# A change to a kernel

A Trainium2 kernel in Tile. Each change is traced through the code before it is run; then its result is given, and at the end why.

## The inputs

From the reference program:

~~~python
D_MODEL = 1024
BATCH = 1
SEQ = 1024
DEPTH = 1
HG_HEADS = 4
HG_DK = 128
HG_DV = 128
HG_CHUNK = 64
HG_QK_WIDTH = HG_HEADS * HG_DK
HG_V_WIDTH = HG_HEADS * HG_DV
ATT_Q_HEADS = 8
ATT_KV_HEADS = 2
ATT_GROUP = ATT_Q_HEADS // ATT_KV_HEADS
ATT_HEAD_DIM = 64
ATT_Q_WIDTH = ATT_Q_HEADS * ATT_HEAD_DIM
ATT_KV_WIDTH = ATT_KV_HEADS * ATT_HEAD_DIM
WINDOW = 128
ATT_BLOCK = 128
PROJ_SIZES = (HG_QK_WIDTH, HG_QK_WIDTH, HG_V_WIDTH, HG_V_WIDTH,
              ATT_Q_WIDTH, ATT_KV_WIDTH, ATT_KV_WIDTH, D_MODEL, D_MODEL)
PROJ_WIDTH = sum(PROJ_SIZES)
N_GROUPS = 4
EXPERTS_PER_GROUP = 8
N_EXPERTS = N_GROUPS * EXPERTS_PER_GROUP
TOP_K_IN_GROUP = 2
D_EXPERT = 512
MOE_BLOCK = 256
DN_ALPHA = (2.0 * DEPTH) ** 0.25
DN_BETA = (8.0 * DEPTH) ** -0.25
LN_EPS = 1e-5
RMS_EPS = 1e-6
NEG_INF = -1e30
kernel_name = "hybrid_hgrn2_swa_hiermoe_deepnorm"
_drawn_inputs = setup_inputs
def setup_inputs(seed: int = 0) -> dict:
    key = jax.random.key(seed)
    ks = jax.random.split(key, 20)
    n = jax.random.normal
    f32 = jnp.float32
    L = DEPTH
    return {
        "x": n(ks[0], (BATCH, SEQ, D_MODEL), f32),
        "lb_logits": 0.1 * n(ks[1], (DEPTH + 1, HG_QK_WIDTH), f32),
        "w_in": n(ks[2], (L, D_MODEL, PROJ_WIDTH), f32) * D_MODEL ** -0.5,
        "hg_norm_w": 1.0 + 0.02 * n(ks[3], (L, HG_DV), f32),
        "sinks": 0.5 * n(ks[4], (L, ATT_Q_HEADS), f32),
        "w_branch_a": n(ks[5], (L, HG_V_WIDTH, D_MODEL), f32) * HG_V_WIDTH ** -0.5,
        "w_branch_b": n(ks[6], (L, ATT_Q_WIDTH, D_MODEL), f32) * ATT_Q_WIDTH ** -0.5,
        "w_out": n(ks[7], (L, D_MODEL, D_MODEL), f32) * (D_MODEL ** -0.5 * DN_BETA),
        "ln1_g": 1.0 + 0.02 * n(ks[8], (L, D_MODEL), f32),
        "ln1_b": 0.02 * n(ks[9], (L, D_MODEL), f32),
        "router_group_w": n(ks[10], (L, D_MODEL, N_GROUPS), f32) * D_MODEL ** -0.5,
        "router_group_b": 0.01 * n(ks[11], (L, N_GROUPS), f32),
        "router_expert_w": n(ks[12], (L, D_MODEL, N_EXPERTS), f32) * D_MODEL ** -0.5,
        "router_expert_b": 0.01 * n(ks[13], (L, N_EXPERTS), f32),
        "w_exp_gate": n(ks[14], (L, N_EXPERTS, D_MODEL, D_EXPERT), f32) * D_MODEL ** -0.5,
        "w_exp_up": n(ks[15], (L, N_EXPERTS, D_MODEL, D_EXPERT), f32) * D_MODEL ** -0.5,
        "w_exp_down": n(ks[16], (L, N_EXPERTS, D_EXPERT, D_MODEL), f32) * (D_EXPERT ** -0.5 * DN_BETA),
        "ln2_g": 1.0 + 0.02 * n(ks[17], (L, D_MODEL), f32),
        "ln2_b": 0.02 * n(ks[18], (L, D_MODEL), f32),
    }
def setup_inputs(seed=0):
    import zlib
    import numpy as np
    out = dict(_drawn_inputs(seed))
    spreads = {}
    factors = {'lb_logits': 7.395,
     'hg_norm_w': 22.478,
     'sinks': 19.7,
     'router_group_b': 25.445,
     'router_expert_b': 5.706,
     'ln2_g': 8.265,
     'ln2_b': 8.349}
    for name, (base, spread) in spreads.items():
        noise = np.random.default_rng([zlib.crc32(name.encode()), seed]).standard_normal(out[name].shape)
        drawn = base * np.exp(spread * noise) if base else spread * noise
        out[name] = __import__('jax').numpy.asarray(drawn.astype(out[name].dtype))
    for name, factor in factors.items():
        out[name] = (out[name] * factor).astype(out[name].dtype)
    return out
~~~

## The kernel

This version passes the check below. Parts that the changes do not touch are left out, as marked.

~~~python
import numpy as np
import concourse.bass as bass
import concourse.tile as tile
from concourse import mybir
F32 = mybir.dt.float32
F32R = mybir.dt.float32r
I32 = mybir.dt.int32
AF = mybir.ActivationFunctionType
ALU = mybir.AluOpType
AX = mybir.AxisListType
PSUM = bass.MemoryType.PSUM
DRAM = bass.MemoryType.DRAM
T = 1024
D = 1024
# ... lines 15 to 22 left out
def constants():
    r = np.arange(128)[:, None]
    c = np.arange(128)[None, :]
    parts = {}
    parts["ident"] = (r == c)
    parts["le"] = (r <= c)
    parts["lt"] = (r < c)
    parts["gt"] = (r > c)
    parts["ones"] = np.ones((128, 128))
    parts["slot"] = np.tile(np.arange(128)[None, :], (128, 1))
    parts["low"] = np.tile(np.arange(32)[None, :] - 64, (128, 1))
    parts["group"] = np.tile(np.arange(32)[None, :] // 8 - 64, (128, 1))
    parts["tok"] = np.arange(8)[None, :] * 128 + r
    for h in LEVELS[2:]:
        parts[f"lev{h}"] = (r // (2 * h) == c // (2 * h)) & (r % (2 * h) < h) & (c % (2 * h) >= h)
    slope = 2.0 ** -(np.arange(8) + 1.0)
    dist = np.mod(r - c, 128)
    parts["alibi"] = np.concatenate([-slope[2 * i + par] * dist for par in range(2) for i in range(4)], axis=1)
    where, at, arrays = {}, 0, []
    for k, a in parts.items():
        a = np.asarray(a, np.float32)
        where[k] = (at, at + a.shape[1])
        at += a.shape[1]
        arrays.append(a)
    return np.ascontiguousarray(np.concatenate(arrays, axis=1)), where
CONST, WHERE = constants()
# ... lines 49 to 55 stand in the diff
    LA = 3
    def __init__(self, tc, aps):
        self.tc, self.nc, self.a = tc, tc.nc, aps
        self.prev_state = None
    def dump(self, name, ap):
        if "dbg_" + name in self.a:
            self.nc.sync.dma_start(self.a["dbg_" + name], ap)
    def tile(self, shape, dt, tag, bufs, name=None):
        name = name or tag
        if tag in self.S2:
            tag, bufs = "s2", self.n2
        pool = self.base if tag in ("q4", "st2", "base") else self.sb
        if tag == "base":
            tag = name
        return pool.tile(list(shape), dt, name=name, tag=tag, bufs=bufs)
    def q4(self, shape, dt=F32, name="q4"):
        return self.tile(shape, dt, "q4", self.NQ, name)
    def st2(self, shape=(128, 512)):
        return self.tile(shape, F32, "st2", 4)
    def bank(self, tag, shape=(128, 512)):
        return self.ps.tile(list(shape), F32, name=tag, tag=tag, bufs=self.banks[tag])
    def split(self, hi, lo, src):
        self.nc.scalar.copy(hi, src)
        self.nc.vector.tensor_sub(lo, src, hi.bitcast(F32))
# ... lines 80 to 84 left out
    def c(self, name):
        lo, hi = WHERE[name]
        return self.const[:, lo:hi]
# ... lines 88 to 92 left out
    def x4(self, shape=(128, D), dt=F32, name="x4"):
        return self.tile(shape, dt, "x4", self.NX, name)
# ... lines 95 to 113 left out
    def setup_more(self):
# ... lines 115 to 120 left out
        nc.sync.dma_start(self.sink, a["sinks"].partition_broadcast(128))
        self.negc = self.tile([128, 1], F32, "negc", 1)
        nc.vector.memset(self.negc, NEG)
    def load_x(self, half):
        nc = self.nc
        xs = []
        for i in range(4):
# ... lines 128 to 130 left out
            xs.append(t)
        return xs
    def transpose_x(self, half, xs):
# ... lines 134 to 136 left out
        self.xh.append(h)
        self.xl.append(l)
        for tp in range(2):
            for j in range(4):
                ps = self.bank("mm", (128, 2, 256))
                for k in range(2):
                    for i in range(2):
                        nc.tensor.transpose(ps[:, k, i * 128:i * 128 + 128],
                                            xs[2 * tp + i][:, (2 * j + k) * 128:(2 * j + k + 1) * 128], self.c("ident"))
                s = slice(tp * 256, tp * 256 + 256)
                self.split(h[j][:, :, s], l[j][:, :, s], ps)
    def xT(self, k, t0, n):
        half, o = t0 // 512, t0 % 512
        return self.xh[half][k // 2][:, k % 2, o:o + n], self.xl[half][k // 2][:, k % 2, o:o + n]
    def wload(self, c0):
        raws = []
        for q in range(2):
            raw = self.q4([128, 4, 256], name=f"wr{c0}")
            self.nc.sync.dma_start(raw, self.a["w_in"].rearrange("(k p) c -> p k c", p=128)[:, 4 * q:4 * q + 4, c0:c0 + 256])
            raws.append(raw)
        return raws
    def wsplit(self, raws):
        out = []
        for raw in raws:
            h = self.q4([128, 4, 256], F32R, "wh")
            l = self.q4([128, 4, 256], F32R, "wl")
            self.split(h, l, raw)
            out.append((h, l))
        return out
    def proj_T(self, w, ct, half):
        ps = self.bank("mm")
        s = slice(ct * 128, ct * 128 + 128)
        for k in range(8):
            h, l = w[k // 4]
            xh, xl = self.xT(k, half * 512, 512)
# ... lines 172 to 174 left out
    def proj_t(self, w, pair):
        ps = self.bank("mm", (128, 2, 256))
        for i in range(2):
            for k in range(8):
                h, l = w[k // 4]
                xh, xl = self.xT(k, (2 * pair + i) * 128, 128)
# ... lines 181 to 184 left out
    def run(gen):
        while True:
            try:
                next(gen)
# ... lines 189 to 191 left out
    def weave(main, filler, total, start=0.0):
        fed, t = 0.0, 0.0
        for i, fn in enumerate(main):
            while t is not None and fed < start + i * (total - start) / len(main):
                t = next(filler, None)
                fed += t or 0.0
            fn()
        while t is not None:
            t = next(filler, None)
    def att_proj(self):
# ... lines 202 to 204 left out
        raw = self.wload(2048)
        x1 = self.load_x(1)
# ... lines 207 to 210 left out
        w = self.wsplit(raw)
# ... lines 212 to 218 left out
        self.transpose_x(1, x1)
# ... lines 220 to 230 left out
        for half in range(2):
# ... lines 232 to 237 left out
            vts.append(vt)
        for half, vt in enumerate(vts):
            tp = self.bank("pa", (128, 4, 128))
            for i in range(4):
                nc.tensor.transpose(tp[:, i], vt[:, i * 128:i * 128 + 128], self.c("ident"))
            nc.vector.tensor_copy(self.av[:, 4 * half:4 * half + 4, :, 0:64], tp.rearrange("p i (g d) -> p i g d", g=2))
    def attention(self):
        nc = self.nc
        lo, hi = slice(0, 64), slice(64, 128)
        V = {}
# ... lines 248 to 264 left out
        def scores(n, g):
            qs = V["qs", n]
            cs, pv = n % 2, 1 - n % 2
            sc = self.bank("sc", (128, 4, 2, 128))
# ... lines 269 to 275 left out
            mask = self.c("lt").bitcast(I32)[:, None, :]
            if n:
                for b in range(2):
                    nc.vector.copy_predicated(s[:, 2 * b:2 * b + 2], mask.to_broadcast([128, 2, 128]), sc[:, 2 * b:2 * b + 2, pv])
            else:
                nc.vector.copy_predicated(s, mask.to_broadcast([128, 4, 128]), self.negc[:, :, None].to_broadcast([128, 4, 128]))
# ... lines 282 to 285 left out
            nc.vector.tensor_reduce(m, s, axis=AX.X, op=ALU.max)
# ... lines 287 to 289 left out
            nm = self.tile([128, 4], F32, "anm", 2)
            nc.vector.tensor_scalar(nm, m, -1.0, None, op0=ALU.mult)
            nc.scalar.activation(sk, sk, AF.Exp)
            for i in range(4):
                nc.scalar.activation(s[:, i], s[:, i], AF.Exp, bias=nm[:, i:i + 1])
            V["s", n, g] = s, sk
        def turn(n, g):
            s, _ = V["s", n, g]
            pt = self.bank("pa", (128, 4, 128))
            for i in range(4):
                nc.tensor.transpose(pt[:, i], s[:, i], self.c("ident"))
            pc = self.tile([128, 4, 128], F32, "apc", 2)
            nc.vector.tensor_mul(pc, pt, self.c("le")[:, None, :].to_broadcast([128, 4, 128]))
            pp = None
            if n:
                pp = self.tile([128, 4, 128], F32, "app", 2)
                nc.vector.tensor_mul(pp, pt, self.c("gt")[:, None, :].to_broadcast([128, 4, 128]))
            V["p", n, g] = pc, pp
        def values(n, g):
            _, sk = V.pop(("s", n, g))
            pc, pp = V.pop(("p", n, g))
            o_ps = self.bank("pa", (128, 4, 65))
# ... lines 312 to 315 left out
            den = self.tile([128, 4, 1], F32, "ad", 2)
            nc.vector.tensor_add(den, o_ps[:, :, 64:65], sk[:, :, None])
            nc.vector.reciprocal(den, den)
            nc.vector.tensor_mul(V["ob", n][:, g::2], o_ps[:, :, 0:64], den.to_broadcast([128, 4, 64]))
        def out(n):
            self.out_T(V.pop(("ob", n)).rearrange("p h d -> p (h d)"), self.obd, n, "pa")
        prep(0)
        groups = []
        for n in range(8):
            for g in range(2):
                at = 8 * n + 4 * g
                groups += [(at, lambda n=n, g=g: scores(n, g)), (at + 5.5, lambda n=n, g=g: turn(n, g)),
                           (at + 10.6, lambda n=n, g=g: values(n, g))]
            groups.append((8 * n + 18.7, lambda n=n: out(n)))
        return [fn for _, fn in sorted(groups, key=lambda t: t[0])]
    def out_T(self, src, dst, n, tag):
        nc = self.nc
        ps = self.bank(tag, (128, 4, 128))
        for k in range(4):
            nc.tensor.transpose(ps[:, k], src[:, k * 128:k * 128 + 128], self.c("ident"))
# ... lines 336 to 338 left out
    def hg_consts(self):
# ... lines 340 to 344 left out
        nc.vector.tensor_sub(l, l, m[:, None, :].to_broadcast([128, 2, 4]))
        nc.scalar.activation(l, l, AF.Exp)
        nc.vector.tensor_add(m, l[:, 0], l[:, 1])
        nc.vector.reciprocal(m, m)
# ... lines 349 to 351 left out
        nc.vector.tensor_scalar(self.om, self.lb, -1.0, 1.0, op0=ALU.mult, op1=ALU.add)
        self.nw = self.tile([128, 128], F32, "base", 1, "nw")
        nc.sync.dma_start(self.nw, a["norm_w"].partition_broadcast(128))
    def stream(self):
# ... lines 356 to 358 left out
        raws = [self.wload(cols.pop(0)), self.wload(cols.pop(0))]
        w = self.wsplit(raws.pop(0))
        for p in plan:
            if p is None:
# ... lines 363 to 365 left out
            yield next(gen)
            w = self.wsplit(raws.pop(0)) if raws else None
            if cols:
                raws.append(self.wload(cols.pop(0)))
# ... lines 370 to 372 left out
    def forget(self, c0, w):
        nc = self.nc
        for half in range(2):
            for ct in range(2):
# ... lines 377 to 381 left out
                nc.scalar.activation(e, e, AF.Ln, bias=1.0)
                nc.scalar.activation(e, e, AF.Exp, scale=-1.0)
                nc.vector.tensor_scalar(e, e, self.om[:, hd:hd + 1], self.lb[:, hd:hd + 1], op0=ALU.mult, op1=ALU.add)
                lf = self.st2()
                nc.scalar.activation(lf, e, AF.Ln)
                nc.vector.tensor_scalar(e, e, -1.0, 1.0, op0=ALU.mult, op1=ALU.add)
# ... lines 388 to 401 left out
    def gate(self, c0, w):
        for pair in range(4):
# ... lines 404 to 406 left out
            self.nc.vector.tensor_mul(ev, ev, self.nw[:, None, :].to_broadcast([128, 4, 128]))
            self.nc.sync.dma_start(self.token_rows(self.hg, pair, c0 - 1536), e)
    def branch_gate(self, c0, w):
        nc = self.nc
        for ct in range(2):
            for half in range(2):
# ... lines 413 to 415 left out
                nc.vector.tensor_scalar(e, e, 0.5, 0.5, op0=ALU.mult, op1=ALU.add)
                nc.sync.dma_start(self.gated[(c0 - 2816) // 128 + ct, :, half * 512:half * 512 + 512], e)
    def silu(self, ps, shape):
# ... lines 419 to 421 left out
        nc.vector.tensor_scalar(e, e, 0.5, 0.5, op0=ALU.mult, op1=ALU.add)
        nc.vector.tensor_mul(e, e, ps)
        return e
    def hgrn(self):
        nc = self.nc
        mm = nc.tensor.matmul
        V = {}
# ... lines 429 to 431 left out
        def mask(name):
            m = self.c("ident") if name == 0 else lev[:, WHERE[f"lev{name}"][0] - lo:WHERE[f"lev{name}"][1] - lo]
            return m.bitcast(I32)[:, None, :].to_broadcast([128, 4, 128])
        def load(n):
            t0 = slice(n * 128, n * 128 + 128)
            for nm, src in (("hl", self.hl[:, :, t0]), ("hk", self.hk[:, :, t0]), ("hq", self.hq[:, :, t0]),
                            ("hv", self.hv[t0].rearrange("p (h k) -> p h k", h=4)),
                            ("hg", self.hg[t0].rearrange("p (h k) -> p h k", h=4))):
                V[nm, n] = self.tile([128, 4, 128], F32, nm, 2)
                nc.sync.dma_start(V[nm, n], src)
# ... lines 442 to 444 left out
        def diag(n):
            pp = self.bank("pb", (128, 4, 128))
# ... lines 447 to 449 left out
        def prep_level(n, h):
# ... lines 451 to 456 left out
            ref = bv[:, :, 0, h - 1:h].to_broadcast([128, ns, h])
# ... lines 458 to 467 left out
        def level(n, h):
            e, st = V.pop(("e", n, h)), V["st", n]
            pp = self.bank("pb", (128, 4, 128))
# ... lines 471 to 485 left out
        def prep_decay(n):
            b = V["hl", n]
            kdT = self.tile([128, 4, 128], F32, "hkT", 1)
            for hd in range(4):
                nc.scalar.activation(kdT[:, hd], b[:, hd], AF.Exp, scale=-1.0, bias=b[:, hd, 127:128])
# ... lines 491 to 497 left out
        def decay(n):
            kdT, _, _ = V["d", n]
            kp = self.bank("pb", (128, 4, 128))
            for hd in range(4):
                nc.tensor.transpose(kp[:, hd], kdT[:, hd], self.c("ident"))
# ... lines 503 to 505 left out
        def state(n):
            kd, v, ebl = V.pop(("kd", n)), V["hv", n], V["d", n][2]
            sp = self.bank("pb", (128, 4, 128))
# ... lines 509 to 513 left out
            else:
                for hd in range(4):
                    nc.vector.scalar_tensor_tensor(S[:, hd], V["S", n - 1][:, hd], ebl[:, hd:hd + 1], sp[:, hd],
                                                   op0=ALU.mult, op1=ALU.add)
            V["S", n] = S
        def output(n):
            st, v, qb, gt = V.pop(("st", n)), V["hv", n], V["d", n][1], V["hg", n]
            op = self.bank("pb", (128, 4, 128))
# ... lines 522 to 528 left out
            nc.vector.tensor_reduce(ss, sq, axis=AX.X, op=ALU.add)
            self.rsqrt(ss, 1.0 / 128, RMS_EPS)
            o = self.tile([128, 4, 128], F32, "ho", 2)
            for hd in range(4):
                nc.vector.scalar_tensor_tensor(o[:, hd], op[:, hd], ss[:, hd:hd + 1], gt[:, hd], op0=ALU.mult, op1=ALU.mult)
            V["o", n] = o
        def out(n):
            self.out_T(V.pop(("o", n)).rearrange("p h d -> p (h d)"), self.oad, n, "pb")
        none = lambda: None
        groups = []
        for n in range(8):
            at = 11 * n
            groups.append((at, lambda n=n: prep_diag(n), lambda n=n: diag(n)))
            for i, h in enumerate(reversed(LEVELS)):
# ... lines 543 to 545 left out
                groups.append((at + 1 + i, pre, lambda n=n, h=h: level(n, h)))
            groups.append((at + 8, lambda n=n: prep_decay(n), lambda n=n: decay(n)))
            groups.append((at + 10.5, none, lambda n=n: state(n)))
            groups.append((at + 9.6, none, lambda n=n: output(n)))
            groups.append((at + 13.5, none, lambda n=n: out(n)))
# ... lines 551 to 553 left out
        for _, pre, _ in groups[:ahead]:
            pre()
        def group(i):
# ... lines 557 to 559 left out
        return [lambda i=i: group(i) for i in range(len(groups))]
    def rsqrt(self, ap, scale, eps):
        nc = self.nc
        nc.vector.tensor_scalar(ap, ap, scale, eps, op0=ALU.mult, op1=ALU.add)
        nc.gpsimd.tensor_tensor(ap, ap, self.mhalf[:, 0:ap.shape[1]], op=ALU.pow)
    def mixing_loads(self):
        nc = self.nc
        self.stages = {}
        self.wab, self.ot, self.gates = {}, {}, {}
        wv = [self.a[nm].rearrange("(k p) c -> p k c", p=128) for nm in ("w_a", "w_b")]
        def load_wab(b, jt):
            raw = self.q4([128, 2, 4, 128], name="wab")
            for i in range(2):
                nc.sync.dma_start(raw[:, i], wv[i][:, :, jt * 128:jt * 128 + 128])
            self.at(b + 1, lambda: self.halves(self.wab, jt, raw))
        def load_o(b, half, nm, j):
            raw = self.q4([128, 2, 512], name=f"o{nm}")
            d = self.obd if nm == "b" else self.oad
            nc.sync.dma_start(raw, d.rearrange("k p t -> p k t")[:, 2 * j:2 * j + 2, half * 512:half * 512 + 512])
            self.at(b + 1, lambda: self.halves(self.ot, (nm, j), raw))
        def load_gates(half, jt):
            self.gates[jt] = []
            for b in range(2):
                g = self.st2()
# ... lines 584 to 591 stand in the diff
        dst[key] = h, l
    def mixing_start(self):
        load_wab, load_o, load_gates = self.loads = self.mixing_loads()
        def first():
            for j in range(4):
                load_o(-2, 0, "ba"[j // 2], j % 2)
        def second():
            for fn in self.stages.pop(-1):
                fn()
            for jt in range(2):
                load_wab(-2, jt)
        def third():
            for fn in self.stages.pop(-1):
                fn()
        return first, second, third
    def mixing(self):
        nc = self.nc
        g1 = self.bcast("ln1_g", "x4")
# ... lines 610 to 617 stand in the diff
        self.eid = self.tile([128, 8, 2], F32, "eid", 1)
        self.wt = self.tile([128, 8, 2], F32, "wt", 1)
        wov = self.a["w_out"].rearrange("(k p) c -> p k c", p=128)
        wo, xr, mg, u, before = {}, {}, {}, {}, {}
        wab, ot, gates, stages, halves = self.wab, self.ot, self.gates, self.stages, self.halves
        load_wab, load_o, load_gates = self.loads
        def at(d, b, fn):
            d.setdefault(b, []).append(fn)
        def load_wo(b, p):
# ... lines 627 to 633 stand in the diff
        def branch(half, jt):
            pss = []
            h, l = wab.pop(jt)
            for b, nm in enumerate("ab"):
                ps = self.bank("mm")
                for k in range(4):
                    oh, ol = ot[nm, k // 2]
                    self.mm3(ps, h[:, b, k], l[:, b, k], oh[:, k % 2], ol[:, k % 2], k == 0, k == 3)
                pss.append(ps)
            if jt % 2 == 0:
                mg[jt // 2] = self.q4([128, 2, 512], F32R, "mh"), self.q4([128, 2, 512], F32R, "ml")
            def post():
                ga, gb = gates.pop(jt)
                nc.vector.tensor_mul(ga, ga, pss[0])
                nc.vector.tensor_mul(gb, gb, pss[1])
                nc.vector.tensor_add(ga, ga, gb)
                mh, ml = mg[jt // 2]
                self.split(mh[:, jt % 2], ml[:, jt % 2], ga)
            return post
        def project(b, i, c):
            ps = self.bank("mm")
            s = slice((i % 4) * 128, (i % 4) * 128 + 128)
            for k in range(8):
                h, l = mg[k // 2]
                wh, wl = wo[4 * c + k // 2]
                self.mm3(ps, h[:, k % 2, s], l[:, k % 2, s], wh[:, k % 2], wl[:, k % 2], k == 0, k == 7)
            if c == 0:
                u[i] = self.x4(name="u"), self.tile([128, 2, 6], F32, "lst", 2)
            def post():
                t, st = u[i]
                cs = slice(c * 512, c * 512 + 512)
                nc.vector.scalar_tensor_tensor(t[:, cs], xr[i][:, cs], ALPHA, ps, op0=ALU.mult, op1=ALU.add)
# ... lines 666 to 672 stand in the diff
                cs = slice(c * 512, c * 512 + 512)
# ... lines 674 to 685 stand in the diff
            for jt in range(8):
                main.append(lambda b, half=half, jt=jt: branch(half, jt))
                if (half, jt) not in ((0, 0), (0, 1)):
                    at(before, b0 + jt - 2, lambda b, jt=jt: load_wab(b, jt))
                if (half, jt) != (0, 0):
                    at(before, b0 + jt - 1, lambda b, half=half, jt=jt: load_gates(half, jt))
            for i in range(4 * half, 4 * half + 4):
                bi = b0 + 8 + 2 * (i % 4)
                for c in range(2):
                    main.append(lambda b, i=i, c=c: project(b, i, c))
                at(before, bi - 1, lambda b, i=i: load_xr(i))
        for p in range(8):
            at(before, p, lambda b, p=p: load_wo(b, p))
        for j in range(4):
            at(before, 9 + j, lambda b, j=j: load_o(b, 1, "ba"[j // 2], j % 2))
        self.first_pieces()
        for b in range(24, 31):
            for _ in range(2 if b % 2 else 1):
                at(before, b, lambda b: self.fetch())
        load_gates(0, 0)
        b = 0
        while b < len(main) or stages:
            for fn in before.pop(b, []):
                fn(b)
            post = main[b](b) if b < len(main) else None
            due = stages.get(b, [])
            while due:
                due.pop(0)()
            stages.pop(b, None)
            if post:
                post()
            b += 1
            if b >= 31:
                for _ in range(4):
                    self.fetch(True)
    def stats(self, st, eps):
        nc = self.nc
        mv = self.tile([128, 2], F32, "lmv", 2)
        nc.vector.bn_aggr(mv, st)
        self.rsqrt(mv[:, 1:2], 1.0, eps)
        nm = self.tile([128, 1], F32, "lnm", 2)
        nc.vector.scalar_tensor_tensor(nm, mv[:, 0:1], -1.0, mv[:, 1:2], op0=ALU.mult, op1=ALU.mult)
        return mv, nm
    def bcast(self, name, tag):
# ... lines 730 to 822 stand in the diff
        self.tw = self.tile([128, 32], F32, "base", 1, "tw")
        nc.vector.tensor_copy(self.tw, self.table[:, 64:96])
        self.xg = [self.x4(name=f"xg{i}") for i in range(2)]
        for t in self.xg:
            nc.gpsimd.memset(t, 0.0)
        for e in range(2):
            self.gather(e)
        cn = self.bank("pa", (128, 32))
        nc.tensor.matmul(cn, self.c("ones"), self.asum, start=True, stop=True)
        mx = self.tile([128, 1], F32, "cmx", 1)
        nc.vector.tensor_reduce(mx, cn, axis=AX.X, op=ALU.max)
        self.most = self.tile([128, 1], I32, "base", 1, "cmi")
        nc.vector.tensor_copy(self.most, mx)
    def indices(self, table, tag):
        nc = self.nc
        gf = self.tile([128, 32], F32, "base", 1, "gf" + tag)
        nc.vector.tensor_scalar(gf, table[:, 0:32], -FAR, FAR, op0=ALU.mult, op1=ALU.add)
        nc.vector.tensor_add(gf, gf, table[:, 32:64])
        gi = self.tile([128, 32], I32, "base", 1, "gi" + tag)
        nc.vector.tensor_copy(gi, gf)
        return gf, gi
    def gather(self, e):
        if e < NE:
            self.nc.gpsimd.indirect_dma_start(self.xg[e % 2], None, self.x1d, bass.IndirectOffsetOnAxis(ap=self.gi[:, e:e + 1], axis=0),
                                              bounds_check=T - 1, oob_is_err=False)
    def accumulate(self, idx, y):
        self.nc.gpsimd.indirect_dma_start(self.zd, bass.IndirectOffsetOnAxis(ap=idx, axis=0), y, None,
                                          bounds_check=T - 1, oob_is_err=False, compute_op=ALU.add)
# ... lines 851 to 864 left out
    def fetch(self, first=False):
        n = len(self.fetched)
        if n >= len(self.pieces) or first and n >= self.NRAW:
# ... lines 868 to 878 left out
        self.fetched.append(ins)
# ... lines 880 to 884 left out
    def turn_x(self, e):
# ... lines 886 to 890 left out
        for j in range(2):
            ps = self.bank("pb", (128, 4, 128))
            for k in range(4):
                nc.tensor.transpose(ps[:, k], x[:, (4 * j + k) * 128:(4 * j + k + 1) * 128], self.c("ident"))
            pss.append(ps)
        def post():
            xh = self.x4([128, 8, 128], F32R, "xh")
            xl = self.x4([128, 8, 128], F32R, "xl")
            for j, ps in enumerate(pss):
# ... lines 900 to 903 left out
    def turn_h(self, e):
        nc = self.nc
        hh = self.V.pop(("h", e))
        ps = self.bank("pb", (128, 4, 128))
        for k in range(4):
            nc.tensor.transpose(ps[:, k], hh[:, k * 128:k * 128 + 128], self.c("ident"))
        def post():
            th = self.tile([128, 4, 128], F32R, "hth", 2)
            tl = self.tile([128, 4, 128], F32R, "htl", 2)
# ... lines 913 to 915 left out
    def piece(self, e, m, k):
        nc = self.nc
        h, l = self.V.pop(("w", e, m, k))
        if m == "w_d":
            th, tl = self.V["hT", e]
            if k == 0:
                self.V["d", e] = self.bank("mm"), self.bank("mm")
            for c, ps in enumerate(self.V["d", e]):
# ... lines 924 to 926 left out
        if k == 0:
            self.V[m, e] = self.bank("mm")
# ... lines 929 to 934 left out
        def post():
            if m == "w_g":
                hh = self.tile([128, 512], F32, "hh", 2)
                nc.scalar.activation(hh, ps, AF.Silu)
                self.V["h", e] = hh
            else:
                hh = self.V["h", e]
                nc.vector.tensor_mul(hh, hh, ps)
        return post
    def result(self, e):
        nc = self.nc
        last = e >= NE - 2
        y = self.x4(name="y")
        if last:
            yh, yl = self.q4([128, D], F32R, "yh"), self.q4([128, D], F32R, "yl")
            self.late.append((yh, yl))
        for j, ps in enumerate(self.V.pop(("d", e))):
# ... lines 952 to 955 left out
        if not last:
            self.accumulate(self.gi[:, e:e + 1], y)
    def halve(self, i):
# ... lines 959 to 961 left out
        raw = self.raws.pop(i)
        h = self.q4(raw.shape, F32R, name="eh")
        l = self.q4(raw.shape, F32R, name="el")
        self.split(h, l, raw)
        self.V["w", e, m, k] = h, l
    def moe(self):
        self.late, self.V = [], {}
# ... lines 969 to 973 left out
        def turn(i, fn):
            posts.setdefault(i + 1, []).append(fn())
        at = {p: i for i, p in enumerate(self.pieces)}
        turns = {3: [lambda: self.turn_x(1)]}
        for e in range(NE):
            g = at[e, "w_u", 3] + (4 if e != NE - 1 else 1)
            if e == NE - 2:
                g = at[e, "w_u", 3] + 3
            turns.setdefault(g, []).append(lambda e=e: self.turn_h(e))
            if e + 2 < NE:
                turns.setdefault(at[e, "w_d", 1], []).append(lambda e=e: self.turn_x(e + 2))
        for i in range(n):
            self.halve(i + self.LA)
            for fn in posts.pop(i, []):
                fn()
            for fn in turns.pop(i, []):
                turn(i, fn)
                if i == at[NE - 1, "w_d", 0]:
                    for fn in posts.pop(i + 1):
                        fn()
            post = self.piece(*self.pieces[i])
            if post:
                posts.setdefault(i + 1 + (i < n - 8), []).append(post)
# ... lines 997 to 1001 left out
        for k in sorted(posts):
            for fn in posts[k]:
                fn()
        self.final()
    def last_places(self):
# ... lines 1007 to 1010 left out
        for j in range(2):
            oh = self.q4([128, T], F32R, "oh")
            nc.vector.tensor_scalar(oh, it, self.gf[:, NE - 2 + j:NE - 1 + j], None, op0=ALU.is_equal)
            self.places.append(oh)
    def load_z(self):
        self.zs = []
        for i in range(8):
            z = self.q4([128, D], name="z")
            self.nc.sync.dma_start(z, self.zd[i * 128:i * 128 + 128, :])
            self.zs.append(z)
        self.g2 = self.bcast("ln2_g", "x4")
        self.b2 = self.bcast("ln2_b", "x4")
    def final(self):
        nc = self.nc
        V = {}
        def add(i):
            st = self.tile([128, 2, 6], F32, "lst", 2)
            z = self.zs[i]
            for n in range(2):
                c = slice(512 * n, 512 * n + 512)
                ps = self.bank("mm")
                for j, (yh, yl) in enumerate(self.late):
# ... lines 1033 to 1038 left out
        def norm(i):
            mv, nm = V[i]
            z = self.zs[i]
            for n in range(2):
                c = slice(512 * n, 512 * n + 512)
                nc.scalar.activation(z[:, c], z[:, c], AF.Identity, bias=nm, scale=mv[:, 1:2])
            c0, c1 = slice(0, 512), slice(512, 1024)
            nc.gpsimd.tensor_mul(z[:, c0], z[:, c0], self.g2[:, c0])
            nc.vector.tensor_mul(z[:, c1], z[:, c1], self.g2[:, c1])
            nc.vector.tensor_add(z[:, c1], z[:, c1], self.b2[:, c1])
            nc.vector.tensor_add(z[:, c0], z[:, c0], self.b2[:, c0])
            nc.sync.dma_start(self.a["out"][i * 128:i * 128 + 128, :], z)
        add(0)
        for i in range(8):
            if i + 1 < 8:
                add(i + 1)
            norm(i)
# ... lines 1056 to 1063 left out
    def next_places(self):
        nc, vec = self.nc, self.nc.vector
        vec.tensor_scalar(self.rank, self.rank, -128.0, None, op0=ALU.add)
        tab = self.bank("tb", (128, 96))
        for i in range(8):
            for j in range(2):
                pay = self.small((3, 32), "opay", 1)
                vec.tensor_scalar(pay[:, 0], self.c("low"), self.eid[:, i, j:j + 1], None, op0=ALU.is_equal)
                vec.tensor_scalar(pay[:, 1], pay[:, 0], self.c("tok")[:, i:i + 1], None, op0=ALU.mult)
                vec.tensor_scalar(pay[:, 2], pay[:, 0], self.wt[:, i, j:j + 1], None, op0=ALU.mult)
                at = self.small(128, "oat", 1)
                vec.tensor_scalar(at, self.c("slot"), self.rank[:, i, j:j + 1], None, op0=ALU.is_equal)
                nc.tensor.matmul(tab, at, pay.rearrange("p c e -> p (c e)"), start=i + j == 0, stop=i == 7 and j == 1)
        gf, _ = self.indices(tab, "o")
        out = self.small(64, "otab", 1)
        vec.tensor_copy(out[:, 0:32], gf)
        vec.tensor_copy(out[:, 32:64], tab[:, 64:96])
        nc.sync.dma_start(self.tab, out)
    def more(self, e):
# ... lines 1083 to 1085 left out
        ix = self.tile([128, 1], I32, "oix", 1)
        nc.vector.tensor_copy(ix, tb[:, 0])
        x = self.x4()
        nc.vector.memset(x, 0.0)
        nc.gpsimd.indirect_dma_start(x, None, self.x1d, bass.IndirectOffsetOnAxis(ap=ix, axis=0),
                                     bounds_check=T - 1, oob_is_err=False)
        xT = self.x4([128, 8, 128])
        for j in range(2):
            ps = self.bank("pb", (128, 4, 128))
            for k in range(4):
                nc.tensor.transpose(ps[:, k], x[:, (4 * j + k) * 128:(4 * j + k + 1) * 128], self.c("ident"))
            nc.scalar.copy(xT[:, 4 * j:4 * j + 4], ps)
        out = []
        for nm in ("w_g", "w_u"):
            ps = self.bank("mm")
            wv = self.a[nm][bass.ds(e, 1)].rearrange("o (k p) c -> p (o k) c", p=128)
            for k in range(8):
                w = self.st2()
                nc.sync.dma_start(w, wv[:, k])
                nc.tensor.matmul(ps, xT[:, k], w, start=k == 0, stop=k == 7)
            out.append(ps)
        hh = self.tile([128, 512], F32, "hh", 2)
        nc.scalar.activation(hh, out[0], AF.Silu)
        nc.vector.tensor_mul(hh, hh, out[1])
        ps = self.bank("pb", (128, 4, 128))
        for k in range(4):
            nc.tensor.transpose(ps[:, k], hh[:, k * 128:k * 128 + 128], self.c("ident"))
        hT = self.tile([128, 4, 128], F32, "rxT", 2)
        nc.scalar.copy(hT, ps)
        y = self.x4()
        wv = self.a["w_d"][bass.ds(e, 1)].rearrange("o (k p) c -> p (o k) c", p=128)
        for j in range(2):
            ps = self.bank("mm")
# ... lines 1119 to 1123 left out
        self.accumulate(ix, y)
    def build(self):
        pool = self.tc.tile_pool
        with pool(name="base", bufs=1) as self.base, pool(name="dr", bufs=1, space=DRAM) as self.dr:
            self.setup()
            self.n2 = 15
            self.banks = {"mm": 3, "sc": 1, "pa": 3}
            with pool(name="sb1", bufs=1, reuse_waits="tile") as self.sb, \
                    pool(name="ps1", bufs=1, space=PSUM, reuse_waits="tile") as self.ps, self.pe_order():
# ... lines 1133 to 1139 left out
            with pool(name="sb2", bufs=1, reuse_waits="tile") as self.sb, \
                    pool(name="ps2", bufs=1, space=PSUM, reuse_waits="tile") as self.ps, self.pe_order():
                groups = self.hgrn()
                for n, fn in zip((16, 11, 7), self.mixing_start()):
                    groups.insert(len(groups) - n, fn)
# ... lines 1145 to 1147 left out
            self.banks = {"mm": 4, "pa": 1, "tb": 1, "pb": 2}
            with pool(name="ps3", bufs=1, space=PSUM, reuse_waits="tile") as self.ps, \
                    pool(name="sb3", bufs=1, reuse_waits="tile") as self.sb:
# ... lines 1151 to 1153 left out
                self.dump("x1", self.x1d)
# ... lines 1155 to 1159 left out
def arrays(inputs):
    f = {k: np.ascontiguousarray(v) for k, v in inputs.items()}
    return {
# ... lines 1163 to 1172 left out
        "w_r": np.concatenate([f["router_group_w"][0], f["router_expert_w"][0]], axis=1),
        "b_r": np.concatenate([f["router_group_b"][0], f["router_expert_b"][0]]),
# ... lines 1175 to 1192 left out
~~~

## The check

Each version is built for the chip and then run in the instruction-level simulator with its race detector on. The run must end, and the outputs must be finite and agree with the reference within bounds. A version can fail by a data race, a semaphore race, a deadlock, NaN or inf, wrong values, a read of memory that it has not written, or a refusal by the build. The simulator fills memory that was never written with NaN and refuses most reads of bytes that still belong to an earlier tile. Tile gives a tile its slot at its first write; tiles of one tag take their slots in the order in which the code first writes them, while other ready work may be reordered; a deadlock over slots is found when the kernel is built. The race detector takes semaphore waits and drains, with what follows from them, as order. Queue order serves between TensorE's matmuls and transposes, except in the row-tile case below; on another engine it does not order a compute instruction's write after an earlier compute instruction's read, whatever the distance. It also counts as data races, when nothing orders them, two engines on one PSUM bank and 32-partition quadrant, reads included; two matmuls from different row tiles of one tiling mode into one bank and quadrant; and two Pool instructions in which different Q7 cores both read or both write the same 16 partitions, the cores being counted from each operand's start partition. A wait on an engine's compute instruction covers its earlier compute instructions. Most reads of SBUF or PSUM bytes last written under another tensor's name are refused, padding included.

## Change 1, to the kernel above

~~~diff
--- before.py
+++ after.py
@@ -49,7 +49,7 @@
 NCORE = WHERE["tok"][1]
 class Builder:
     S2 = {"ob", "as", "apc", "app", "oT", "hq", "hk", "hl", "hv", "hg", "hkd", "hkT", "hqb", "hst", "hE", "hS", "hsq", "ho",
-          "rxT", "hh", "hth", "htl"}
+          "rxT", "rlT", "hh", "hth", "htl"}
     NQ = 36
     NX = 8
     NRAW = 27
@@ -584,8 +584,9 @@
                 nc.sync.dma_start(g, self.gated[8 * b + jt, :, half * 512:half * 512 + 512])
                 self.gates[jt].append(g)
         return load_wab, load_o, load_gates
-    def at(self, b, fn):
-        self.stages.setdefault(b, []).append(fn)
+    def at(self, b, fn, first=False):
+        d = self.stages.setdefault(b, [])
+        d.insert(0 if first else len(d), fn)
     def halves(self, dst, key, raw):
         h, l = self.q4(raw.shape, F32R, "h"), self.q4(raw.shape, F32R, "l")
         self.split(h, l, raw)
@@ -610,8 +611,8 @@
         b1 = self.bcast("ln1_b", "x4")
         self.wr = self.tile([128, 8, 36], F32, "wr", 1)
         nc.sync.dma_start(self.wr, self.a["w_r"].rearrange("(k p) c -> p k c", p=128))
-        self.br = self.tile([128, 36], F32, "br", 1)
-        nc.sync.dma_start(self.br, self.a["b_r"].partition_broadcast(128))
+        self.br = self.tile([36, 1], F32, "br", 1)
+        nc.sync.dma_start(self.br, self.a["b_r"][:, None])
         self.asum = None
         self.table = self.bank("tb", (128, 96))
         self.rank = self.tile([128, 8, 2], F32, "rank", 1)
@@ -627,7 +628,7 @@
             raw = self.q4([128, 2, 512], name="wo")
             c, kp = p // 4, p % 4
             nc.sync.dma_start(raw, wov[:, 2 * kp:2 * kp + 2, c * 512:c * 512 + 512])
-            at(stages, b + 1, lambda: halves(wo, p, raw))
+            self.at(b + 1, lambda: halves(wo, p, raw))
         def load_xr(i):
             xr[i] = self.x4(name="xr")
             nc.sync.dma_start(xr[i], self.a["x"][i * 128:i * 128 + 128, :])
@@ -666,7 +667,7 @@
                 nc.vector.bn_stats(st[:, c], t[:, cs])
                 if c == 1:
                     mv, nm = self.stats(st, LN_EPS)
-                    at(stages, b + 1, lambda: norm(b + 1, i, t, mv, nm))
+                    self.at(b + 1, lambda: norm(b + 1, i, t, mv, nm), True)
             return post
         def norm(b, i, t, mv, nm):
             for c in range(2):
@@ -674,12 +675,17 @@
                 nc.scalar.activation(t[:, cs], t[:, cs], AF.Identity, bias=nm, scale=mv[:, 1:2])
                 nc.vector.tensor_mul(t[:, cs], t[:, cs], g1[:, cs])
                 nc.vector.tensor_add(t[:, cs], t[:, cs], b1[:, cs])
-            at(stages, b + (i < 7), lambda: store(i, t))
-            for d, fn in enumerate(self.router(i, t)):
-                at(stages, b + 1 + d, fn)
+            self.at(b + (i < 7), lambda: store(i, t))
+            for d, fn in enumerate(router(i, t)):
+                self.at(b + 1 + d, fn)
         def store(i, t):
             for d in (self.x1d, self.zd):
                 nc.sync.dma_start(d[i * 128:i * 128 + 128, :], t)
+        def router(i, t):
+            batch = next(g for g in self.BATCHES if i in g)
+            if i == batch[0]:
+                self.batch = list(self.router(batch))
+            return [lambda fn=fn: fn(i, t) for fn in self.batch[:2]] + (self.batch[2:] if i == batch[-1] else [])
         main = []
         for half in range(2):
             b0 = 16 * half
@@ -730,93 +736,112 @@
         t = self.x4(name=name)
         self.nc.sync.dma_start(t, self.a[name].partition_broadcast(128))
         return t
-    def small(self, n, nm, bufs=2):
+    def small(self, n, nm, bufs=1):
         return self.tile([128] + (list(n) if isinstance(n, tuple) else [n]), F32, "r" + nm, bufs)
-    def router(self, i, x1):
+    BATCHES = ((0, 1, 2, 3), (4, 5), (6, 7))
+    def router(self, batch):
         nc, vec, t = self.nc, self.nc.vector, self.small
         V = {}
         low = self.c("low")
-        def turn():
-            V["xT"] = []
+        n = len(batch)
+        lT = self.tile([36, n, 128], F32, "rlT", 1)
+        def turn(i, x1):
+            V["xT", i] = []
             for j in range(2):
                 ps = self.bank("pb", (128, 4, 128))
                 for k in range(4):
                     nc.tensor.transpose(ps[:, k], x1[:, (4 * j + k) * 128:(4 * j + k + 1) * 128], self.c("ident"))
                 xT = self.tile([128, 4, 128], F32, "rxT", 2)
                 nc.scalar.copy(xT, ps)
-                V["xT"].append(xT)
-        def first_max(vals, n, nm, ix):
-            mx = t(1, nm + "m")
+                V["xT", i].append(xT)
+        def logits(i, _):
+            lg = self.bank("pa", (36, 128))
+            for j, xT in enumerate(V.pop(("xT", i))):
+                for k in range(4):
+                    nc.tensor.matmul(lg, self.wr[:, 4 * j + k], xT[:, k], start=j + k == 0, stop=j == 1 and k == 3)
+            nc.scalar.activation(lT[:, i - batch[0]], lg, AF.Identity, bias=self.br)
+        def first_max(vals, w, nm, ix):
+            mx = t((n, 1), nm + "m")
             vec.tensor_reduce(mx, vals, axis=AX.X, op=ALU.max)
-            c = t(n, nm + "c")
-            vec.scalar_tensor_tensor(c, vals, mx, low[:, 0:n], op0=ALU.is_ge, op1=ALU.mult)
+            c = t((n, w), nm + "c")
+            for k in range(n):
+                vec.scalar_tensor_tensor(c[:, k], vals[:, k], mx[:, k], low[:, 0:w], op0=ALU.is_ge, op1=ALU.mult)
             vec.tensor_reduce(ix, c, axis=AX.X, op=ALU.min)
             return mx
         def choose():
-            lg = self.bank("pa", (128, 36))
-            for j, xT in enumerate(V["xT"]):
-                for k in range(4):
-                    nc.tensor.matmul(lg, xT[:, k], self.wr[:, 4 * j + k], start=j + k == 0, stop=j == 1 and k == 3)
-            l = t(36, "l")
-            vec.tensor_add(l, lg, self.br)
-            gl, el = l[:, 0:4], l[:, 4:36]
-            gi = t(1, "gi")
+            l = self.bank("pa", (128, n, 36))
+            for k in range(n):
+                nc.tensor.transpose(l[:, k], lT[:, k], self.c("ident")[0:36, 0:36])
+            gl, el = l[:, :, 0:4], l[:, :, 4:36]
+            gi = t((n, 1), "gi")
             gm = first_max(gl, 4, "g", gi)
-            em = t(32, "em")
-            vec.tensor_scalar(em, self.c("group"), gi, -3.0e38, op0=ALU.not_equal, op1=ALU.mult)
+            em = t((n, 32), "em")
+            for k in range(n):
+                vec.tensor_scalar(em[:, k], self.c("group"), gi[:, k], -3.0e38, op0=ALU.not_equal, op1=ALU.mult)
             vec.tensor_add(em, em, el)
-            eid = self.eid[:, i]
-            pay = self.tile([128, 2, 3, 32], F32, "rpay", 1)
-            m1 = first_max(em, 32, "a", eid[:, 0:1])
-            vec.tensor_scalar(pay[:, 0, 0], low, eid[:, 0:1], None, op0=ALU.is_equal)
-            vec.scalar_tensor_tensor(em, pay[:, 0, 0], -3.0e38, em, op0=ALU.mult, op1=ALU.add)
-            m2 = first_max(em, 32, "b", eid[:, 1:2])
-            vec.tensor_scalar(pay[:, 1, 0], low, eid[:, 1:2], None, op0=ALU.is_equal)
-            asg = t(32, "asg")
-            vec.tensor_add(asg, pay[:, 0, 0], pay[:, 1, 0])
-            d = t(1, "dd")
-            vec.tensor_sub(d, m2, m1)
-            ge = t(4, "ge")
-            vec.tensor_scalar(ge, gl, gm, None, op0=ALU.subtract)
+            eid = self.eid[:, batch[0]:batch[0] + n]
+            pay = self.x4([128, n, 2, 3, 32], F32, "rpay")
+            ms = []
+            for j in range(2):
+                ms.append(first_max(em, 32, "ab"[j], eid[:, :, j:j + 1]))
+                for k in range(n):
+                    vec.tensor_scalar(pay[:, k, j, 0], low, eid[:, k, j:j + 1], None, op0=ALU.is_equal)
+                for k in range(n if j == 0 else 0):
+                    vec.scalar_tensor_tensor(em[:, k], pay[:, k, 0, 0], -3.0e38, em[:, k], op0=ALU.mult, op1=ALU.add)
+            asg = t((n, 32), "asg")
+            vec.tensor_add(asg, pay[:, :, 0, 0], pay[:, :, 1, 0])
+            sums = [self.asum]
+            for k in range(n):
+                new = t(32, "sum", 6)
+                if sums[-1] is None:
+                    vec.tensor_copy(new, asg[:, k])
+                else:
+                    vec.tensor_add(new, sums[-1], asg[:, k])
+                sums.append(new)
+            self.asum = sums[-1]
+            d = t((n, 1), "dd")
+            vec.tensor_sub(d, ms[1], ms[0])
+            ge = t((n, 4), "ge")
+            vec.tensor_sub(ge, gl, gm.to_broadcast([128, n, 4]))
+            V["r"] = asg, pay, sums, ge, d
+        def place():
+            asg, pay, sums, ge, d = V["r"]
+            b0 = batch[0]
+            rk = self.bank("pa", (128, n, 32))
+            for k in range(n):
+                nc.tensor.matmul(rk[:, k], self.c("lt"), asg[:, k], start=True, stop=sums[k] is None)
+                if sums[k] is not None:
+                    nc.tensor.matmul(rk[:, k], self.c("ones"), sums[k], start=False, stop=True)
             nc.scalar.activation(ge, ge, AF.Exp)
             nc.scalar.activation(d, d, AF.Exp)
-            V["r"] = asg, pay, ge, d
-        def place():
-            asg, pay, ge, d = V["r"]
-            rk = self.bank("pa", (128, 32))
-            nc.tensor.matmul(rk, self.c("lt"), asg, start=True, stop=self.asum is None)
-            if self.asum is not None:
-                nc.tensor.matmul(rk, self.c("ones"), self.asum, start=False, stop=True)
-            gs = t(1, "gs")
+            rr = t((n, 2, 32), "rr", 1)
+            for j in range(2):
+                vec.tensor_mul(rr[:, :, j], pay[:, :, j, 0], rk)
+            vec.tensor_reduce(self.rank[:, b0:b0 + n], rr, axis=AX.X, op=ALU.add)
+            at = self.x4([128, n, 2, 128], F32, "rat")
+            for k in range(n):
+                for j in range(2):
+                    vec.tensor_scalar(at[:, k, j], self.c("slot"), self.rank[:, b0 + k, j:j + 1], None, op0=ALU.is_equal)
+            gs = t((n, 1), "gs")
             vec.tensor_reduce(gs, ge, axis=AX.X, op=ALU.add)
-            den = t(1, "den")
-            vec.tensor_scalar(den, d, 1.0, gs, op0=ALU.add, op1=ALU.mult)
+            den = t((n, 1), "den")
+            vec.scalar_tensor_tensor(den, d, 1.0, gs, op0=ALU.add, op1=ALU.mult)
             vec.tensor_scalar(den, den, ALPHA, None, op0=ALU.mult)
-            wt = self.wt[:, i]
-            vec.reciprocal(wt[:, 0:1], den)
-            vec.tensor_mul(wt[:, 1:2], wt[:, 0:1], d)
-            vec.tensor_scalar(pay[:, :, 1], pay[:, :, 0], self.c("tok")[:, i:i + 1], None, op0=ALU.mult)
-            for j in range(2):
-                vec.tensor_scalar(pay[:, j, 2], pay[:, j, 0], wt[:, j:j + 1], None, op0=ALU.mult)
-            rr = t((2, 32), "rr")
-            vec.tensor_mul(rr, pay[:, :, 0], rk[:, None, :].to_broadcast([128, 2, 32]))
-            vec.tensor_reduce(self.rank[:, i], rr, axis=AX.X, op=ALU.add)
-            at = self.tile([128, 2, 128], F32, "rat", 1)
-            for j in range(2):
-                vec.tensor_scalar(at[:, j], self.c("slot"), self.rank[:, i, j:j + 1], None, op0=ALU.is_equal)
-            new = t(32, "sum")
-            if self.asum is None:
-                vec.tensor_copy(new, asg)
-            else:
-                vec.tensor_add(new, self.asum, asg)
-            self.asum = new
+            wt = self.wt[:, b0:b0 + n]
+            vec.reciprocal(wt[:, :, 0:1], den)
+            vec.tensor_mul(wt[:, :, 1:2], wt[:, :, 0:1], d)
+            for k in range(n):
+                vec.tensor_scalar(pay[:, k, :, 1], pay[:, k, :, 0], self.c("tok")[:, b0 + k:b0 + k + 1], None, op0=ALU.mult)
+                for j in range(2):
+                    vec.tensor_scalar(pay[:, k, j, 2], pay[:, k, j, 0], wt[:, k, j:j + 1], None, op0=ALU.mult)
             V["t"] = at, pay
         def enter():
             at, pay = V["t"]
-            for j in range(2):
-                nc.tensor.matmul(self.table, at[:, j], pay[:, j].rearrange("p c e -> p (c e)"),
-                                 start=i + j == 0, stop=i == 7 and j == 1)
-        return turn, choose, place, enter
+            for k in range(n):
+                for j in range(2):
+                    nc.tensor.matmul(self.table, at[:, k, j], pay[:, k, j].rearrange("p c e -> p (c e)"),
+                                     start=batch[k] + j == 0, stop=batch[k] == 7 and j == 1)
+        return turn, logits, choose, place, enter
     def slots(self):
         nc = self.nc
         self.gf, self.gi = self.indices(self.table, "")
~~~

### Trace

1. Hunks in diff order.
 - `S2` gains `"rlT"`, so that tile takes tag `s2` with `self.n2` slots.
 - `at` gains `first`, inserting at the head of a stage list.
 - `self.br` shrinks from [128,36] to [36,1], loaded from `b_r[:, None]`.
 - `load_wo`, `post` and `norm` use `self.at` in place of `at(stages, ...)`; `norm` goes to the head.
 - A local `router(i, t)` groups tokens by `BATCHES`.
 - `small` defaults to one buffer.
 - `router(batch)` computes transposed logits in a (36,128) `pa` bank, then a batched choose, place and enter. `rpay` and `rat` move to tag `x4` (8 slots).

2. Stage lists. `stages` in `mixing` is `self.stages`, so `self.at` writes the dictionary that the loop pops. Does a head insert disturb a list being drained? `post` at step b inserts into key b+1, which is not being drained. For i=7, `norm` at 32 calls `self.at(32, store)`. The key exists because `norm` came from it, so `due` is the same list object, and the append is seen before `stages.pop(b, None)`. The local `at(d, b, fn)` remains only for `before`.

3. Timing by hand. For half 0, i=0: bi=8, projects at 8 and 9, norm 10, turn 11, logits 12. For i=3: norm 16, turn 17, logits 18, choose 19, place 20, enter 21. Half 1: norms at 26, 28, 30, 32. Batch (4,5): turn5 29, logits5 30, choose 31, place 32, enter 33. Batch (6,7): turn6 31, logits6 32, turn7 33, logits7 34, choose 35, place 36, enter 37. `self.batch` is replaced at 26 and 30, but queued entries hold their own functions, so choose of (4,5) at 31 still uses its closure. `turn` and `logits` are wrapped with (i, t); the other three take no argument and are called with none. The loop runs on while `stages` is non-empty, to 37.

4. Logits. `matmul(lg, self.wr[:, 4 * j + k], xT[:, k])`: lhsT [128,36], rhs [128,128], output [36,128], 512 B in one bank. Row index (4j+k)·128+p matches both the `(k p)` layout of `w_r` and the columns transposed by `turn`. `start` falls at j=k=0, `stop` at j=1,k=3. ScalarE adds the bias per partition with `bias=self.br`, [36,1] against 36 output partitions: legal, written by the DMA under that name.

5. Is `lT` wholly written before it is read? `lT[:, i - batch[0]]` is written for indices 0..3 (or 0..1) over 36 partitions × 128; choose reads `lT[:, k]` for the same k, after the last logits in code order, and Tile places the wait. The transpose has input [36,128], identity [36,36], output [128,36]. Four outputs make 144 columns, 576 B, one bank. Successive transposes clear bits in the bank but leave data, and nothing accumulates there; the Trainium skill's PSUM page says packed transposes are sound for that reason. All start at partition 0, so no second row tile of this mode enters the bank.

6. `pa` has one buffer. Its sequence of first writes near the end is lg5 (30), l (31), then rk of (4,5) and lg6 at 32, lg7 (34), l (35), rk (36), cn. Can one wait on something later? lg is read by the activation in the same function. l is read by the max reduce and the `is_ge` instructions of `first_max` on `gl`, the `em` add and the `ge` subtract, all inside choose. rk is read by the two `rr` multiplies inside place. Each closes itself. l and rk have only VectorE as reader, lg only ScalarE, so no two engines read one of these tiles together.

7. rk. For each k, `lt` starts a group and `ones` × `sums[k]` ends it before the next k begins. A later start clears finished groups' bits, not data. `sums[k]` holds blocks before k: `[asum, +asg0, ...]`. For batch 0, k=0, `sums[0]` is None and `stop` is true. For (4,5), `sums[0]` is the total of blocks 0..3. Ranks match the old running total.

8. `sum` has six slots and eight writes: 4, 2, 2. The seventh write, at step 35, reuses the first. Its readers are the first add and the place of batch 0 at 20. The eighth reuses the second, likewise done. The final `asum` lives until cn.

9. `x4` with eight slots: does moving two tiles there deadlock? Batch 0: pay at 19, at at 20, freed at 21; the next xr comes at 23. Live then: g1, b1, pay, at, perhaps u3. Batch (4,5): at 31 live are g1, b1, xr7, u6, u7 and pay, six; at 32 `rat` makes seven before counting releases (xr7 ends at 31). u5 was last read by its store and turn at 29. Batch (6,7) at 35 and 36 sees less. `enter` needs only `at`, `pay` and the table bank, so both are released without a later x4 write. Sizes: pay 4·2·3·32·4 = 3072 B, at 4096 B; the x4 slot is 4096 B, so no growth.

10. Single-buffer smalls: `am` and `bm`, `ac` and `bc` differ by tag. `asg`, `dd`, `ge` live from choose to place (31 to 32) and the next choose is 35. `next_places` passes 1 explicitly. Space: old tags with `rpay` and `rat` come to about 4.4 KiB; the new ones to about 4.1 KiB, and `br` shrinks. `lT` is 2048 B, the size of `rxT`. The `n2` of this phase is in left-out lines; `lT` is released in choose and each `rxT` in its logits, so even few slots make progress.

11. Values. `low` and `group` arithmetic is unchanged per k, with `mx[:, k]` and `gi[:, k]` [128,1] scalars. The second maximum masks only the first choice. `den` = (d+1)·gs, with d [128,n,1] after its Exp. Both Exp calls moved to place, ahead of the `gs` and `den` reads. `pay[:, k, :, 1]` and `[:, k, j, 2]` are filled before `enter`; all 96 columns and all of `at` are written. `enter` starts only at `batch[k] + j == 0` and stops at block 7, j=1, so the table accumulates across batches in its own bank.

12. Operand rules. Each VectorE instruction takes one PSUM input: `vals`, `el`, `gl` or `rk`. GpSimd gets none. `tensor_reduce` into [128,n,1] keeps the reduced axis, while `m` and `rank` drop it. The old [128,1] from [128,32] also kept it, so element counts agree; a stricter shape check in three dimensions cannot be excluded from the print.

13. Weighing. No ordering, slot or value fault came out. The riskiest new access is `pay`/`at` in the x4 ring, closed by `return turn, logits, choose, place, enter` being spaced so that batches never overlap there. The remaining doubt is a build refusal over reduce shapes or the hidden `n2`. The forecast is a pass.

Verdict before the run: it passes the check (chance of passing: 80 in 100).

### Result

The version passed the check.

## Why change 1 passed

A near version was refused by the build:

~~~text
ValueError: Not enough space for pool "sb3" with 55.90625 kb per partition, max_allocated=0 in MemoryType.SB. There was 51.375 kb per partition left
  Pool allocated at kernel.py:1175
  line 1216, in kernel: Builder(tc, aps).build()
  line 1152, in build: with pool(name="base", bufs=1) as self.base, pool(name="dr", bufs=1, space=DRAM) as self.dr:
~~~

From that version to this one:

~~~diff
--- before.py
+++ after.py
@@ -50,5 +50,5 @@
 class Builder:
     S2 = {"ob", "as", "apc", "app", "oT", "hq", "hk", "hl", "hv", "hg", "hkd", "hkT", "hqb", "hst", "hE", "hS", "hsq", "ho",
-          "rxT", "hh", "hth", "htl"}
+          "rxT", "rlT", "hh", "hth", "htl"}
     NQ = 36
     NX = 8
@@ -781,5 +781,5 @@
             vec.tensor_add(em, em, el)
             eid = self.eid[:, batch[0]:batch[0] + n]
-            pay = self.tile([128, n, 2, 3, 32], F32, "rpay", 1)
+            pay = self.x4([128, n, 2, 3, 32], F32, "rpay")
             ms = []
             for j in range(2):
~~~

It could most easily have broken on SBUF space in pool `sb3`. The message states the rule: the pool needed 55.90625 kb per partition and 51.375 were left, 4.53125 too many.

The near version differs in two places. There `rlT`, not in `S2`, had its own tag: 4·128·4 = 2048 B at n = 4. And `rpay` had one too: 4·2·3·32·4 = 3072 B. Together that is 5 KiB.

Here `"rlT"` in `S2` makes `tag, bufs = "s2", self.n2`, and `pay = self.x4([128, n, 2, 3, 32], F32, "rpay")` joins the `x4` ring. Tags share slots sized to their largest tile, by the tile-pool rule. A 2048 B `rlT` is no larger than the [128, 4, 128] tiles of `s2`, and 3072 B fits the 4096 B `x4` slot. Neither tag grows, so the need falls to 50.90625 kb, 0.46875 under the limit; that total is arithmetic on the message, not printed by a run.

Sharing adds slot order. `rpay` and `rat` are released by `enter` without a later `x4` write, `rlT` by the transposes in `choose`; the build found no deadlock.

On a chip. No chip run of this version is shown, and a pass in the simulator leaves that open.

The trace in hindsight. Steps 9 and 10 decided it: `pay` at 3072 B in the 4096 B slot ("no growth"), `lT` "the size of `rxT`", and the small tags falling from about 4.4 to 4.1 KiB. With 32-byte padding these recount as 4480 and 4192 B. 

Step 10 formed no pool total; the near message supplies it, and shows that sharing both slots was needed. Step 13 ranked slot order in the `x4` ring above space. Step 10's claim on `s2` rested on an `n2` in left-out lines, and step 12 left the reduce shapes open; the pass settles both for this build.

To carry over. When a change batches work and enlarges tiles, add up the bytes of every tag of its own in the pool, and check that a tile moved into a shared tag fits that tag's slot and is released before the ring needs it.
